# A change to a kernel

A Trainium2 kernel in raw Bass. Each change is traced through the code before it is run; then its result is given, and at the end why.

## The inputs

From the reference program:

~~~python
D_MODEL = 1024
BATCH = 1
SEQ = 128
DEPTH = 2
DEC_BATCH = 1
DEC_SEQ = 512
PAST_LEN = 128
GRID_W = 64
D_MIX = D_MODEL
D_ATTN = D_MIX // 2
D_CONV = D_MIX - D_ATTN
N_HEADS = 4
HEAD_DIM = D_ATTN // (2 * N_HEADS)
V_DIM = 2 * HEAD_DIM
CONV_W = 3
D_FF = 2816
ROPE_BASE = 10000.0
EPS = 1e-6
Q_BLOCK = 128
N_MOD = 6
D_IN = 3 * D_ATTN + 3 * D_CONV
SPLITS = (D_ATTN, 2 * D_ATTN, 3 * D_ATTN, 3 * D_ATTN + D_CONV, 3 * D_ATTN + 2 * D_CONV)
kernel_name = 'hybrid_diffattn_shortconv_dit_step'
_drawn_inputs = setup_inputs
def setup_inputs(seed: int = 0) -> dict:
    key = jax.random.key(seed)
    ks = jax.random.split(key, 24)
    f32 = jnp.float32
    nrm = lambda k, shape, s: jax.random.normal(k, shape, f32) * s
    return {
        'x_prompt': nrm(ks[0], (BATCH, SEQ, D_MODEL), 1.0),
        'x_sample': nrm(ks[1], (DEC_BATCH, DEC_SEQ, D_MODEL), 1.0),
        'cache_k': nrm(ks[2], (DEC_BATCH, DEPTH, PAST_LEN, N_HEADS, 2, HEAD_DIM), 1.0),
        'cache_v': nrm(ks[3], (DEC_BATCH, DEPTH, PAST_LEN, N_HEADS, V_DIM), 1.0),
        'c': nrm(ks[4], (DEC_BATCH, D_MODEL), 1.0),
        'c_ctx': nrm(ks[5], (D_MODEL,), 1.0),
        'w_mod': nrm(ks[6], (DEPTH, D_MODEL, N_MOD * D_MODEL), D_MODEL ** -0.5),
        'b_mod': nrm(ks[7], (DEPTH, N_MOD * D_MODEL), 0.02),
        'norm1_g': 1.0 + nrm(ks[8], (DEPTH, D_MODEL), 0.02),
        'w_in': nrm(ks[9], (DEPTH, D_MODEL, D_IN), D_MODEL ** -0.5),
        'q_norm_g': 1.0 + nrm(ks[10], (DEPTH, HEAD_DIM), 0.02),
        'k_norm_g': 1.0 + nrm(ks[11], (DEPTH, HEAD_DIM), 0.02),
        'lambda_q1': nrm(ks[12], (DEPTH, HEAD_DIM), 0.1),
        'lambda_k1': nrm(ks[13], (DEPTH, HEAD_DIM), 0.1),
        'lambda_q2': nrm(ks[14], (DEPTH, HEAD_DIM), 0.1),
        'lambda_k2': nrm(ks[15], (DEPTH, HEAD_DIM), 0.1),
        'subln_g': 1.0 + nrm(ks[16], (DEPTH, V_DIM), 0.02),
        'conv_w': nrm(ks[17], (DEPTH, CONV_W, D_CONV), CONV_W ** -0.5),
        'conv_norm_g': 1.0 + nrm(ks[18], (DEPTH, D_CONV), 0.02),
        'w_out': nrm(ks[19], (DEPTH, D_MIX, D_MODEL), D_MIX ** -0.5),
        'norm2_g': 1.0 + nrm(ks[20], (DEPTH, D_MODEL), 0.02),
        'w_up': nrm(ks[21], (DEPTH, D_MODEL, 2 * D_FF), D_MODEL ** -0.5),
        'ffn_conv_w': nrm(ks[22], (DEPTH, CONV_W, 2 * D_FF), CONV_W ** -0.5),
        'w_down': nrm(ks[23], (DEPTH, D_FF, D_MODEL), D_FF ** -0.5),
    }
def setup_inputs(seed=0):
    import zlib
    import numpy as np
    out = dict(_drawn_inputs(seed))
    spreads = {}
    factors = {'norm1_g': 2.932,
     'q_norm_g': 8.0,
     'lambda_q1': 3.171,
     'lambda_q2': 4.166,
     'lambda_k2': 5.615,
     'subln_g': 6.35,
     'conv_norm_g': 5.401,
     'norm2_g': 3.163}
    for name, (base, spread) in spreads.items():
        noise = np.random.default_rng([zlib.crc32(name.encode()), seed]).standard_normal(out[name].shape)
        drawn = base * np.exp(spread * noise) if base else spread * noise
        out[name] = __import__('jax').numpy.asarray(drawn.astype(out[name].dtype))
    for name, factor in factors.items():
        out[name] = (out[name] * factor).astype(out[name].dtype)
    return out
~~~

## The kernel

This version passes the check below. Parts that the changes do not touch are left out, as marked.

~~~python
import math
from contextlib import ExitStack
import concourse.bass as bass
import numpy as np
from concourse import mybir
F32 = mybir.dt.float32
F32R = mybir.dt.float32r
ALU = mybir.AluOpType
ACT = mybir.ActivationFunctionType
AX = mybir.AxisListType
ds = bass.ds
P = 128
D = 1024
KT = D // P
DEPTH = 2
SEQ, DEC, PAST = 128, 512, 128
NH, HD, VD = 4, 64, 128
D_ATTN = D_CONV = 512
D_IN = 3 * D_ATTN + 3 * D_CONV
FF = 2816
NMOD = 6
GRID_W = 64
EPS = 1e-6
SCALE = HD ** -0.5
T = 644
HALF = T // 2
C_PROMPT, C_SAMPLE = 1, 130
TOK_TILES = [C_PROMPT] + [C_SAMPLE + P * i for i in range(DEC // P)]
NT = len(TOK_TILES)
# ... lines 30 to 35 stand in the diff
UC = 256
SLOT = KT * UC
CHUNKS = [12, 10]
# ... lines 39 to 49 left out
NORM1, MIXN, NORM2 = NT * KT, 2 * 4, 2 * KT
# ... lines 51 to 68 left out
V_BMOD, V_N1, V_N2, V_CONV, V_CNG, V_SUB, V_FFN = 0, 48, 56, 64, 76, 80, 128
V_ROWS0 = 81
V_FT = 2 * FF // P
V_N = V_FFN + 3 * V_FT
ROUNDS = NH * NT
HALVES = 24
# ... lines 75 to 80 stand in the diff
                norm2_g, w_up, ffn_conv_w, w_down, ident_in, rope_in, y_prompt, y_sample, new_k, new_v):
    ctx = ExitStack()
    with ctx:
        def sb(name, shape, dt=F32, scope=None):
            return (scope or ctx).enter_context(nc.sbuf_tensor(name, shape, dt))
        def sem(name):
            return ctx.enter_context(nc.semaphore(name))
        x = sb("x", [P, KT, T])
        h_hi = sb("h_hi", [P, KT, T], F32R)
        h_lo = sb("h_lo", [P, KT, T], F32R)
# ... lines 91 to 99 stand in the diff
        junk = sb("junk", [P, VD])
        rope = sb("rope", [P, 2, 4, HD])
        rope_q = sb("rope_q", [P, 2, 2, 4, HD])
        vecs = sb("vecs", [P, DEPTH, V_N])
        vl = sb("vl", [P, V_N])
        modv = sb("modv", [P, NMOD, KT, 2])
        gain = sb("gain", [P, KT, 2])
# ... lines 107 to 114 left out
        eps = sb("eps", [P, 1])
# ... lines 116 to 127 left out
        y = sb("y", [P, 4, T], scope=mix)
# ... lines 129 to 132 left out
        kc = sb("kc", [P, D_ATTN], scope=prep)
        prep.close()
        stage = ExitStack()
        xin = sb("xin", [P, NT, D], scope=stage)
        stage.close()
# ... lines 138 to 144 stand in the diff
        mlp = ExitStack()
        g_hi = sb("g_hi", [P, CHUNKS[0] * T], F32R, scope=mlp)
        g_lo = sb("g_lo", [P, CHUNKS[0] * T], F32R, scope=mlp)
        ub = sb("ub", [P, 2, T], scope=mlp)
        cen = tmp
        gt = sb("gt", [P, T], scope=mlp)
# ... lines 151 to 157 left out
        ps = ctx.enter_context(nc.psum_tensor("ps", [P, 8, 512], F32))
        scores = ps[:, 2:5, :].rearrange("p b n -> p (b n)")
        probsT = ps[:, 5:7, :].rearrange("p b n -> p (b n)")
        tmp_t = tmp[:, :, :].rearrange("p a n -> p (a n)")[:, 0:KT * P].rearrange("p (k n) -> p k n", n=P)
        tmp_h = tmp[:, :, :].rearrange("p a (b n) -> p (a b) n", n=HALF)
        xf = x[:, :, :].rearrange("p t n -> p (t n)")
        mf = modv[:, :, :, :].rearrange("p v t s -> p (v t s)")
        raw_full = [sem("raw_full0"), sem("raw_full1")]
        hi_done = [sem("hi_done0"), sem("hi_done1")]
        split_full = [sem("split_full0"), sem("split_full1")]
        unit_done = [sem("unit_done0"), sem("unit_done1")]
        mod_used = sem("mod_used")
        row_read, modT_full, mod_ready = sem("row_read"), sem("modT_full"), sem("mod_ready")
        c_in, small_in, ffn_in, x_in, kv_in, out_done = (
            sem(s) for s in ("c_in", "small_in", "ffn_in", "x_in", "kv_in", "out_done"))
        bank3_first = sem("bank3_first")
        spacer = sem("spacer")
        sq_added, y_out = sem("sq_added"), sem("y_out")
        const_ready, silu_c, setup_full, setup_read = (sem("const_ready"), sem("silu_c"), sem("setup_full"),
                                                       sem("setup_read"))
        lam_ready, lam_exp, cT_ready = sem("lam_ready"), sem("lam_exp"), sem("cT_ready")
# ... lines 179 to 184 stand in the diff
                             "qkT_full", "qkT_read", "v_ready"))
        nk_out = sem("nk_out")
        conv_full, cg_read, xb_read = sem("conv_full"), sem("cg_read"), sem("xb_read")
        qk_full, max_ready, exp_done, a_ready, aT_full, aT_ready, pv_full, o_read = (
            sem(s) for s in ("qk_full", "max_ready", "exp_done", "a_ready", "aT_full", "aT_ready", "pv_full",
                             "o_read"))
        orms_ready, on_ready, oT_full, oT_hi, oT_read, mix_ready = (
            sem(s) for s in ("orms_ready", "on_ready", "oT_full", "oT_hi", "oT_read", "mix_ready"))
        out_full = sem("out_full")
        up_read, taps_ready, silu_ready, gm_ready, gh_ready, g_ready = (
            sem(s) for s in ("up_read", "taps_ready", "silu_ready", "gm_ready", "gh_ready", "g_ready"))
        dn_read = sem("dn_read")
        yT_full, yT_read = sem("yT_full"), sem("yT_read")
# ... lines 198 to 204 left out
        def apart(eng):
            eng.sem_inc(spacer, 1)
# ... lines 207 to 212 left out
        def _(sp):
            def load(b, src, t0, tiles, cols, width):
                hf = tiles // 2
                dst = raw[:, b, 0:tiles * width].rearrange("p (t n) -> p t n", n=width)
                for s in range(2):
                    sp.dma_start(dst[:, s * hf:(s + 1) * hf, :],
                                 src[:, ds(t0 + s * hf, hf), ds(cols, width)]).then_inc(raw_full[b], 16)
# ... lines 220 to 285 left out
        def _(pool):
# ... lines 287 to 290 left out
            with pool.Fori(0, DEPTH) as l:
                pool.wait_ge(stat_full, 3 * l + 1)
                pool.dma_start(kc[:, :], ck[:, ds(l, 1), :].rearrange("p a n -> p (a n)")).then_inc(kv_in, 16)
                pool.dma_start(v[:, 1, :], cv[:, ds(l, 1), :].rearrange("p a n -> p (a n)")).then_inc(kv_in, 16)
# ... lines 295 to 305 left out
        def _(pe):
            mm = nc.tensor.matmul
# ... lines 308 to 329 left out
            def mod_turn(l, h):
                if l is None:
                    pe.wait_ge(row_read, h + 1)
                else:
                    pe.wait_ge(row_read, MOD_LAYER_G * l + h + (MOD_PRE_G + 1))
                    apart(pe)
                for t in range(4):
                    ins = mm(ps[:, 7, 2 * t:2 * t + 2], mod_row[:, t * P:(t + 1) * P], sel[:, :],
                             start=True, stop=True)
                ins.then_inc(modT_full, 1)
            def stat(l, which):
                pe.wait_ge(ssq_ready, 3 * l + (1 + which))
# ... lines 342 to 351 stand in the diff
                for u in range(2):
                    mod_sum(None, h, u, u, 32 * (h + 1))
            def x_sample(ks):
                for k in ks:
# ... lines 356 to 358 left out
                    for t in range(4):
                        ins = nc.tensor.transpose(ps[:, bank, t * P:(t + 1) * P], xin[:, 1 + t, k * P:(k + 1) * P],
                                                  ident[:, :])
# ... lines 362 to 364 left out
            nc.tensor.transpose(ps[:, 0, 0:P], crow[:, :], ident[:, :]).then_inc(setup_full, 1)
# ... lines 366 to 381 left out
            mm(ps[:, 4, :], ones[0:1, :], brow[0:1, 0:512], start=True, stop=True).then_inc(setup_full, 1)
            mm(ps[:, 5, 0:256], ones[0:1, :], brow[0:1, 512:768], start=True, stop=True).then_inc(setup_full, 1)
# ... lines 384 to 390 left out
            mod_turn(None, 2)
            pre_sum(3)
# ... lines 393 to 398 stand in the diff
                    wl = w_lo[:, b, :].rearrange("p (t n) -> p t n", n=UC)
                    out = ps[:, t, c0:c0 + UC]
                    for k in range(KT):
                        if follow:
                            pe.wait_ge(h_ready, (NORM1 + NORM2) * l + (t * KT + k + 1))
                        mm(out, h_hi[:, k, col:col + P], wh[:, k, :], start=k == 0, stop=False)
                        mm(out, h_hi[:, k, col:col + P], wl[:, k, :], start=False, stop=False)
                        ins = mm(out, h_lo[:, k, col:col + P], wh[:, k, :], start=False, stop=k == KT - 1)
                    if t == NT - 1:
                        ins.then_inc(unit_done[b], 1)
                    elif signal:
                        ins.then_inc(qkv_full, 1)
                def pair_steps(h, b, t):
# ... lines 412 to 414 left out
                    elif t % 2:
                        slot = b if u == 0 else 1 - b
# ... lines 417 to 423 stand in the diff
                        pe.wait_ge(split_full[1], usable(l, 1))
# ... lines 425 to 436 stand in the diff
                        mod_turn(l, 0)
                    elif (b, t) == (0, 3):
# ... lines 439 to 444 stand in the diff
                        pe.wait_ge(qkv_read, 2 * NT * l + NT * p + (t + 1 - NT))
                        qkv_unit(0, t, 0, False)
# ... lines 447 to 450 left out
                        for s in range(4):
                            ins = nc.tensor.transpose(ps[:, 5 + t % 2, s * P:(s + 1) * P],
                                                      qn[:, t, s * P:(s + 1) * P], ident[:, :])
                        ins.then_inc(qkT_full, 1)
# ... lines 455 to 473 left out
                def qk_scores(i):
                    hd, t = divmod(i, NT)
# ... lines 476 to 479 left out
                    for s in range(2):
# ... lines 481 to 484 left out
                        for j, (a, e) in enumerate(parts):
                            if s and j:
                                pe.wait_ge(bank3_first, (ROUNDS - NH) * l + (hd * (NT - 1) + t))
# ... lines 488 to 503 left out
                def pv(i):
# ... lines 505 to 509 left out
                    tiles, hd = key_tiles(i), i // NT
# ... lines 511 to 515 left out
                for i in range(HALVES):
# ... lines 517 to 521 left out
                    if 2 <= i < ROUNDS + 2:
                        pv(i - 2)
                    if 1 <= i < ROUNDS + 1:
# ... lines 525 to 535 stand in the diff
                                  for half in (w_hi, w_lo))
                        out = ps[:, 2 * j + h, 0:HALF]
                        for k in range(k0, k1):
                            if n == 0 and j == 0 and k >= 4:
                                pe.wait_ge(mix_ready, MIXN * l + (4 * h + k - 3))
                            hh, hl = (part[:, k, h * HALF:(h + 1) * HALF] for part in (h_hi, h_lo))
                            mm(out, wh[:, k, :], hh, start=k == 0, stop=False)
                            mm(out, wh[:, k, :], hl, start=False, stop=False)
                            ins = mm(out, wl[:, k, :], hh, start=False, stop=k == KT - 1)
# ... lines 545 to 547 left out
                        r = mod_raw(2 * (n + 6) + u)
                        mod_sum(l, n + 6, u, r % 2, landed(l, r))
                    if n == 0:
# ... lines 551 to 560 stand in the diff
                            chain(0, h, 4)
                            chain(1, h, 4)
                        pair_sum(0)
# ... lines 564 to 581 left out
                def up_half(b, h, follow=False):
                    w = [[half[:, b, s * KT * P:(s + 1) * KT * P].rearrange("p (t n) -> p t n", n=P)
                          for s in range(2)] for half in (w_hi, w_lo)]
                    for k in range(KT):
                        if follow:
                            pe.wait_ge(h_ready, (NORM1 + NORM2) * l + (NORM1 + KT * h + k + 1))
                        hh, hl = (part[:, k, h * HALF:(h + 1) * HALF] for part in (h_hi, h_lo))
                        for s in range(2):
                            out = ps[:, 4 * b + 2 * s + h, 0:HALF]
                            mm(out, w[0][s][:, k, :], hh, start=k == 0, stop=False)
                            mm(out, w[0][s][:, k, :], hl, start=False, stop=False)
                            ins = mm(out, w[1][s][:, k, :], hh, start=False, stop=k == KT - 1)
                    if h:
                        ins.then_inc(unit_done[b], 1)
                def up_pair_sum(h, u):
                    r = mod_raw(2 * h + u)
# ... lines 598 to 605 stand in the diff
                up_half(0, 1, follow=True)
                for u in range(2):
                    up_pair_sum(11, u)
# ... lines 609 to 613 left out
                apart(pe)
                up_half(1, 1)
                for c in range(2):
# ... lines 617 to 644 left out
                    last = CHUNKS[c] - 2
                    pe.wait_ge(g_ready, 22 * l + (CH0[c] + last))
# ... lines 647 to 675 left out
        def _(act):
            A = nc.scalar.activation
            def rows(l, h):
                act.wait_ge(mod_used, 2 * h + 2 if l is None else MOD_LAYER * l + (MOD_PRE + 2 * h + 2))
                A(mod_row[:, :], ps[:, 7, :], ACT.Copy).then_inc(row_read, 1)
# ... lines 681 to 683 left out
            act.dma_start(ident[:, :], ident_in).then_inc(c_in, 16)
# ... lines 685 to 687 left out
            A(crow[:, :], crow[:, :], ACT.Silu).then_inc(silu_c, 1)
# ... lines 689 to 707 left out
            A(lam_s[:, :], lam_s[:, :], ACT.Exp).then_inc(lam_exp, 1)
            rows(None, 1)
            for k in range(KT):
# ... lines 711 to 715 left out
                elif k:
                    act.wait_ge(sq_added, k)
                A(sq[:, :], x[:, k, :], ACT.Square).then_inc(sq_ready, 1)
            rows(None, 3)
            with act.Fori(0, DEPTH) as l:
                def split_hi(n, i=None, size=SLOT):
                    b = n % 2
                    act.wait_ge(raw_full[b], at(landed(l, raw_of(n)), i, 32))
# ... lines 724 to 732 stand in the diff
                        ins = A(dst, src, ACT.Identity, bias=modv[:, vec, k, s:s + 1])
                    ins.then_inc(hh_ready, 1)
                split_hi(0)
                rms(0, 1.0 / D)
                for t in range(NT):
                    for k in range(KT):
                        norm_hi(t * KT, k, [(h_hi[:, k, TOK_TILES[t]:TOK_TILES[t] + P], tmp_t[:, k, :],
                                             TILE_SEQ[t])], 0)
# ... lines 741 to 744 left out
                def qk_copy(n):
# ... lines 746 to 750 left out
                    else:
                        t = n - 1 - NT
                        c0 = K_PROMPT if t == 0 else K_SAMPLE + (t - 1) * P
                        dst = kT[:, :, c0:c0 + P]
                    act.wait_ge(qkT_full, 11 * l + (n + 1))
                    A(dst, ps[:, bank, :].rearrange("p (s n) -> p s n", n=P), ACT.Copy).then_inc(qkT_read, 1)
                qk_copy(0)
                for p in range(3):
# ... lines 759 to 766 left out
                    for t in range(NT):
# ... lines 768 to 773 left out
                        if p == 2:
                            A(v[:, t + (t > 0), :], ps[:, t, :], ACT.Copy).then_inc(v_ready, 1)
                            continue
                        n = NT * p + t
                        A(sq[:, 0:D_ATTN], ps[:, t, :], ACT.Square).then_inc(qsq_ready, 1)
                        if n >= 2:
                            act.wait_ge(qk_ready, 2 * NT * l + (n - 1))
                        A(qraw[:, n % 2, :], ps[:, t, :], ACT.Copy).then_inc(qkv_read, 1)
# ... lines 782 to 785 left out
                for i in range(HALVES):
# ... lines 787 to 789 left out
                    if unit % 3 == 0:
# ... lines 791 to 796 left out
                        A(cgb[:, tile, h * HALF:(h + 1) * HALF], ps[:, h, 0:HALF], ACT.Copy).then_inc(cg_read, 1)
                    if 1 <= i < ROUNDS + 1:
                        w = P if (i - 1) % NT == 0 else N_KEY
                        act.wait_ge(aT_full, ROUNDS * l + i)
                        A(aT[:, 0:w], probsT[:, 0:w], ACT.Copy).then_inc(aT_ready, 1)
                    if i < ROUNDS:
# ... lines 803 to 807 left out
                        for s in range(2):
                            ins = A(probs[:, i % 2, s, 0:w], scores[:, s * N_KEY:s * N_KEY + w], ACT.Exp,
                                    bias=nbias[:, i % 2, s:s + 1], scale=SCALE,
                                    accum_out=sums[:, i % 2, s:s + 1])
                        ins.then_inc(exp_done, 1)
                    if 2 <= i < ROUNDS + 2:
                        r = i - 2
                        act.wait_ge(pv_full, ROUNDS * l + (r + 1))
                        A(o[:, r, :], ps[:, 7, 0:VD], ACT.Copy)
                        A(junk[:, :], ps[:, 7, 0:VD], ACT.Square, accum_out=ssq_o[:, r:r + 1]
                          ).then_inc(o_read, 1)
                        if r == ROUNDS - 1:
                            act.drain()
                            A(ssq_o[:, :], ssq_o[:, :], ACT.Sqrt, bias=eps[:, :], scale=1.0 / VD
                              ).then_inc(orms_ready, 1)
# ... lines 823 to 836 stand in the diff
                    kx = at(k % KT * T, i, 2 * T)
                    A(sq[:, :], xf[:, ds(kx, T)] if i is not None else xf[:, kx:kx + T], ACT.Square
                      ).then_inc(sq_ready, 1)
# ... lines 840 to 854 left out
                def up_post(c, b, i, j, nxt_size):
# ... lines 856 to 867 left out
                    A(cen[:, 0, :], cen[:, 0, :], ACT.Silu).then_inc(silu_ready, 1)
                    act.wait_ge(gm_ready, at(22 * l + (gate + 1), i, 2))
                    A(g_hi[:, j * T:(j + 1) * T] if i is None else g_hi[:, ds(i * (2 * T) + j * T, T)],
                      gt[:, :], ACT.Copy).then_inc(gh_ready, 1)
# ... lines 872 to 888 left out
            for j in range(2 * NT):
                act.wait_ge(yT_full, j + 1)
                kh, t = divmod(j, NT)
                A(xin[:, t, kh * 512:(kh + 1) * 512], ps[:, YT_BANKS[j], :], ACT.Copy).then_inc(yT_read, 1)
        @block.vector
        def _(dve):
            V = nc.vector
            def mod_post(l, h):
# ... lines 897 to 899 left out
                vec = h // 2 if l is None else (h // 2 + 2) % NMOD
                c0 = vec * KT + 4 * (h % 2)
                if l is None:
                    bias = vecs[:, 0, V_BMOD + c0:V_BMOD + c0 + 4]
                elif h < 8:
                    bias = vl[:, V_BMOD + c0:V_BMOD + c0 + 4]
                else:
                    bias = vecs[:, :, :].rearrange("p l n -> p (l n)")[
                        :, ds(((DEPTH - 1) - l) * V_N + (V_BMOD + c0), 4)]
                V.tensor_tensor(modv[:, vec, 4 * (h % 2):4 * (h % 2) + 4, :],
                                ps[:, 7, 0:8].rearrange("p (t s) -> p t s", s=2),
                                bias.unsqueeze(2).broadcast_to([P, 4, 2]), ALU.add).then_inc(mod_ready, 1)
            V.memset(crow[:, :], 0.0)
            dve.drain()
# ... lines 914 to 918 left out
            dve.drain()
# ... lines 920 to 934 left out
            dve.drain()
# ... lines 936 to 948 left out
            dve.drain()
# ... lines 950 to 955 left out
            dve.drain()
# ... lines 957 to 960 left out
            dve.drain()
# ... lines 962 to 965 left out
            def x_copies(ks):
                for k in ks:
                    dve.wait_ge(xT_full, k + 3)
                    V.tensor_copy(x[:, k, C_SAMPLE:C_SAMPLE + DEC], ps[:, (2 + k) % 5, :]).then_inc(xT_read, 1)
            def x_squares(ks):
                for k in ks:
                    dve.wait_ge(sq_ready, k + 1)
                    dve.drain()
                    V.tensor_tensor(ssq[:, :], ssq[:, :], sq[:, :], ALU.add).then_inc(
# ... lines 975 to 983 left out
            with dve.Fori(0, DEPTH) as l:
                def split_lo(n, i=None, size=SLOT):
                    b = n % 2
                    dve.wait_ge(hi_done[b], at(l * SPLIT_SLOT + (n // 2 + 1), i))
                    V.tensor_tensor(w_lo[:, b, 0:size], raw[:, b, 0:size], w_hi[:, b, 0:size].bitcast(F32),
                                    ALU.subtract).then_inc(split_full[b], 1)
                def gains(vec, gain_col):
# ... lines 991 to 1027 stand in the diff
                for a in range(2):
                    g4 = qkg_l[:, a, :].unsqueeze(1).broadcast_to([P, 4, HD])
                    V.tensor_tensor(rope_q[:, a, 0, :, :], rope[:, 0, :, :], g4, ALU.mult)
                    for m in range(2):
                        def member(ap, m):
                            return ap.rearrange("p (a m n) -> p a m n", m=2, n=16)[:, :, m, :]
                        V.tensor_tensor(member(rope_q[:, a, 1, :, :].rearrange("p t n -> p (t n)"), m),
                                        member(rope[:, 1, :, :].rearrange("p t n -> p (t n)"), m),
                                        g4.rearrange("p t (a m n) -> p t a m n", m=2, n=16)[:, :, :, 1 - m, :],
                                        ALU.mult)
                def groups(ap):
                    return ap.rearrange("p (g n) -> p g n", n=HD)
                for p in range(3):
# ... lines 1041 to 1043 left out
                    for t in range(NT if p < 2 else 0):
# ... lines 1045 to 1053 left out
                        dve.drain()
                        V.tensor_tensor(groups(q), groups(q),
                                        st8[:, n % 2, :].unsqueeze(2).broadcast_to([P, 8, HD]), ALU.mult)
                        dve.drain()
# ... lines 1058 to 1070 left out
                        dve.drain()
                        V.tensor_tensor(qn[:, t, :], rt[:, 0, :], rt[:, 1, :], ALU.add).then_inc(qk_ready, 1)
                    split_lo(2 * p + 3)
                mod_post(l, 5)
                for i in range(HALVES):
                    unit, tile, h = i // 4, (i % 4) // 2, i % 2
                    pair, kind = divmod(unit, 3)
                    if 1 <= i < ROUNDS + 1:
# ... lines 1079 to 1082 left out
                        dve.drain()
                        V.tensor_tensor(rec[:, r, 1:2], rec[:, r, 1:2], neglam_l[:, :], ALU.mult)
                        V.tensor_scalar(probs[:, r, 0, 0:w], probs[:, r, 0, 0:w], rec[:, r, 0:1], None, ALU.mult)
                        dve.drain()
                        V.scalar_tensor_tensor(out=probs[:, r, 0, 0:w], in0=probs[:, r, 1, 0:w],
                                               scalar=rec[:, r, 1:2], in1=probs[:, r, 0, 0:w], op0=ALU.mult,
                                               op1=ALU.add).then_inc(a_ready, 1)
                    if i == ROUNDS + 2:
                        dve.wait_ge(orms_ready, l + 1)
                        V.reciprocal(ssq_o[:, :], ssq_o[:, :])
                        dve.drain()
                        V.tensor_tensor(o[:, :, :], o[:, :, :],
                                        ssq_o[:, :].unsqueeze(2).broadcast_to([P, ROUNDS, VD]),
                                        ALU.mult).then_inc(on_ready, 1)
# ... lines 1097 to 1103 left out
                    if kind == 1:
                        dve.wait_ge(cg_read, 8 * l + (4 * pair + i % 4 + 1))
                        V.tensor_tensor(z[:, cols], ps[:, h, 0:HALF], z[:, cols], ALU.mult).then_inc(xb_read, 1)
                        if h:
# ... lines 1108 to 1110 left out
                            dve.drain()
                            V.tensor_scalar(tap[:, tile, :], z, cw(1), None, ALU.mult)
                            for j, off in ((0, 0), (2, 2)):
                                dve.drain()
# ... lines 1115 to 1117 left out
                            dve.drain()
                    elif kind == 2:
# ... lines 1120 to 1122 left out
                        if h:
                            dve.drain()
                            if k == 0:
                                V.tensor_tensor(ssq[:, :], y[:, k, :], y[:, k, :], ALU.mult)
                            else:
# ... lines 1128 to 1130 left out
                                dve.drain()
                                if k < 3:
                                    V.tensor_tensor(ssq[:, :], ssq[:, :], sq[:, :], ALU.add)
                                    dve.drain()
                    if i < ROUNDS:
                        w = P if i % NT == 0 else N_KEY
                        dve.wait_ge(qk_full, ROUNDS * l + (i + 1))
                        V.reduce_max(mx[:, i % 2, :],
                                     scores[:, 0:2 * N_KEY].rearrange("p (s n) -> p s n", s=2)[:, :, 0:w], AX.X)
                        dve.drain()
                        V.tensor_scalar(nbias[:, i % 2, :], mx[:, i % 2, :], -SCALE, None, ALU.mult
                                        ).then_inc(max_ready, 1)
                    if i % 4 == 0 and unit:
                        split_lo(C_U + unit + 1)
                for t in range(NT):
# ... lines 1146 to 1174 stand in the diff
                        g0 = (vec * KT + k) * 2 + s
                        gate = mf[:, g0:g0 + 1] if i is None else mf[:, ds(i * 4 + g0, 1)]
                        a = k * T + c0
                        xs = xf[:, a:a + n] if i is None else xf[:, ds(i * (2 * T) + a, n)]
                        ins = V.scalar_tensor_tensor(out=xs, in0=ps[:, bank + h, p0:p0 + n], scalar=gate, in1=xs,
                                                     op0=ALU.mult, op1=ALU.add)
                    ins.then_inc(signal, 1)
                def add_square(k, i, last):
                    dve.wait_ge(sq_ready, at(16 * l + (KT + k + 1), i, 2))
                    ins = V.tensor_tensor(ssq[:, :], ssq[:, :], sq[:, :], ALU.add)
                    if last:
                        ins.then_inc(ssq_ready, 1)
                    else:
                        dve.drain()
                V.memset(ssq[:, :], 0.0)
                for k in range(KT):
# ... lines 1191 to 1198 left out
                    if k < KT - 1:
                        add_square(k, None, k == KT - 2)
                    if k % 2 and k < KT - 1:
# ... lines 1202 to 1211 stand in the diff
                mod_post(l, 11)
                def up_post(c, b, i, j, nxt_size):
                    n, gate = UP_U[c] + j, CH0[c] + j
                    dve.wait_ge(up_read, at(22 * l + (gate + 3), i, 2))
                    for tap_i, off in ((0, 0), (2, 2)):
                        for s in range(2):
                            w = V_FFN + tap_i * V_FT + s * (V_FT // 2) + gate
                            ins = V.scalar_tensor_tensor(
                                out=cen[:, s, 1:T - 1], in0=ub[:, s, off:off + T - 2],
                                scalar=vl[:, w:w + 1] if i is None else vl[:, ds(i * 2 + w, 1)],
                                in1=cen[:, s, 1:T - 1], op0=ALU.mult, op1=ALU.add)
                        if tap_i == 0:
                            dve.drain()
# ... lines 1225 to 1227 left out
                    V.tensor_tensor(gt[:, :], cen[:, 0, :], cen[:, 1, :], ALU.mult).then_inc(gm_ready, 1)
# ... lines 1229 to 1231 left out
                    V.tensor_tensor(dst, gt[:, :], hi.bitcast(F32), ALU.subtract).then_inc(g_ready, 1)
                for c in range(2):
# ... lines 1234 to 1239 left out
                    if c:
                        V.memset(ssq[:, :], 0.0)
                        dve.drain()
# ... lines 1243 to 1263 left out
    both = np.stack([np.cos(ang), np.sin(ang) * sign]).astype(np.float32)
# ... lines 1265 to 1286 left out
~~~

## The check

Each version is built for the chip and then run in the instruction-level simulator with its race detector on. The run must end, and the outputs must be finite and agree with the reference within bounds. A version can fail by a data race, a semaphore race, a deadlock, NaN or inf, wrong values, a read of memory that it has not written, or a refusal by the build. The simulator fills memory that was never written with NaN and refuses most reads of bytes that still belong to an earlier tile.

## Change 1, to the kernel above

~~~diff
--- before.py
+++ after.py
@@ -30,6 +30,9 @@
 SEQS = [(C_PROMPT, SEQ, 0), (C_SAMPLE, DEC, 1)]
 PIECES = [(C_PROMPT, SEQ, 0, C_PROMPT, 0), (C_SAMPLE, HALF - C_SAMPLE, 0, C_SAMPLE, 1),
           (HALF, C_SAMPLE + DEC - HALF, 1, 0, 1)]
+TILE_CUTS = [(t, max(c0, h * HALF) - c0, min(c0 + P, (h + 1) * HALF) - max(c0, h * HALF), h, max(c0 - h * HALF, 0))
+             for t, c0 in enumerate(TOK_TILES) for h in range(2) if max(c0, h * HALF) < min(c0 + P, (h + 1) * HALF)]
+B_RMS, C_SUM = 5, 400
 N_KEY = PAST + DEC
 TILE_SEQ = [0] + [1] * (DEC // P)
 K_PROMPT, K_PAST, K_SAMPLE = 0, SEQ, SEQ + PAST
@@ -75,6 +78,7 @@
 N_SMALL = 15
 YT_BANKS = [2, 3, 6, 7, 0, 1, 4, 5, 2, 3]
 YT_WAITS = {0: 4, 4: 7, NT: KT}
+OT_BANKS = [2, 3, 4, 0, 1]
 LAM_INIT = [0.8 - 0.6 * math.exp(-0.3 * i) for i in range(DEPTH)]
 def hybrid_step(nc, x_prompt, x_sample, cache_k, cache_v, c_sample, c_ctx, w_mod, b_mod, norm1_g, w_in, q_norm_g,
                 k_norm_g, lambda_q1, lambda_k1, lambda_q2, lambda_k2, subln_g, conv_w, conv_norm_g, w_out,
@@ -91,9 +95,11 @@
         raw = sb("raw", [P, 2, SLOT])
         w_hi = sb("w_hi", [P, 2, SLOT], F32R)
         w_lo = sb("w_lo", [P, 2, SLOT], F32R)
-        rb = sb("rb", [P, T])
+        aT = sb("aT", [P, N_KEY])
+        rms5 = sb("rms5", [P, NT])
         ssq = sb("ssq", [P, T])
         sq = sb("sq", [P, T])
+        diag = sq
         tmp = sb("tmp", [P, 2, T])
         ident = sb("ident", [P, P])
         ones = sb("ones", [P, P])
@@ -138,7 +144,6 @@
         setup = ExitStack()
         att = ExitStack()
         probs = sb("probs", [P, 2, 2, N_KEY], scope=att)
-        aT = rb
         o = sb("o", [P, ROUNDS, VD], scope=att)
         att.close()
         mix.close()
@@ -179,6 +184,8 @@
         xT_full, xT_read = sem("xT_full"), sem("xT_read")
         x_ready, sq_ready, ssq_ready = sem("x_ready"), sem("sq_ready"), sem("ssq_ready")
         stat_full, rms_ready = sem("stat_full"), sem("rms_ready")
+        sum_ready = sem("sum_ready")
+        diag_ready, rb_full = sem("diag_ready"), sem("rb_full")
         tmp_ready, hh_ready, h_ready = sem("tmp_ready"), sem("hh_ready"), sem("h_ready")
         qkv_full, qkv_read, qsq_ready, qsum_ready, qrms_ready, qk_ready, qkT_full, qkT_read, v_ready = (
             sem(s) for s in ("qkv_full", "qkv_read", "qsq_ready", "qsum_ready", "qrms_ready", "qk_ready",
@@ -342,10 +349,19 @@
                 for last, part in enumerate((ssq, sq)):
                     if last and which != 1:
                         pe.wait_ge(sq_ready, 16 * l + KT * (1 + which // 2))
-                    for h in range(2):
-                        ins = mm(ps[:, h, 0:HALF], ones[:, :], part[:, h * HALF:(h + 1) * HALF],
-                                 start=not last, stop=bool(last))
+                    for t in range(NT):
+                        c0 = C_SUM + NT * last + t
+                        ins = mm(ps[:, B_RMS + 1, c0:c0 + 1], part[:, TOK_TILES[t]:TOK_TILES[t] + P], ones[:, 0:1],
+                                 start=True, stop=True)
                 ins.then_inc(stat_full, 1)
+            def spread(l, which):
+                for t, off, n, h, p0 in TILE_CUTS:
+                    if off == 0:
+                        pe.wait_ge(diag_ready, 3 * NT * l + (NT * which + t + 1))
+                    ins = mm(ps[:, B_RMS + h, p0:p0 + n], ones[:, :], diag[:, t * P + off:t * P + off + n],
+                             start=True, stop=True)
+                    if off + n == P:
+                        ins.then_inc(rb_full, 1)
             pe.sem_inc(unit_done[0], 1)
             pe.sem_inc(unit_done[1], 1)
             def pre_sum(h):
@@ -393,6 +409,7 @@
             mod_turn(None, 3)
             with pe.Fori(0, DEPTH) as l:
                 stat(l, 0)
+                spread(l, 0)
                 def qkv_unit(b, t, c0, signal, follow=False):
                     col = TOK_TILES[t]
                     wh = w_hi[:, b, :].rearrange("p (t n) -> p t n", n=UC)
@@ -417,7 +434,6 @@
                         r2 = mod_raw(4 + 2 * b + u) // 2
                         mod_sum(l, h, u, slot,
                                 l * (32 * RAW_SLOT) + (h - b) * 48 + (32 * (RAW_PRE + 1 + r2) - 96))
-                pe.wait_ge(rms_ready, 3 * l + 1)
                 pe.wait_ge(split_full[0], usable(l, 0))
                 for b, t in ((0, 0), (1, 0), (0, 1), (1, 1), (0, 2), (0, 3), (0, 4), (1, 2), (1, 3), (1, 4)):
                     if (b, t) == (1, 0):
@@ -425,12 +441,6 @@
                     qkv_unit(b, t, b * UC, b == 1, follow=b == 0)
                     if (b, t) == (1, 0):
                         mod_sum(l, 0, 0, 0, landed(l, mod_raw(0)))
-                    elif (b, t) == (0, 1):
-                        pe.wait_ge(kv_in, 32 * l + 32)
-                        for s in range(4):
-                            ins = nc.tensor.transpose(ps[:, 5, s * P:(s + 1) * P], kc[:, s * P:(s + 1) * P],
-                                                      ident[:, :])
-                        ins.then_inc(qkT_full, 1)
                     elif (b, t) == (1, 1):
                         mod_sum(l, 0, 1, 1, landed(l, mod_raw(1)))
                     elif (b, t) == (0, 2):
@@ -439,6 +449,11 @@
                         mod_sum(l, 1, 0, 0, landed(l, mod_raw(2)))
                     elif (b, t) == (0, 4):
                         mod_sum(l, 1, 1, 1, landed(l, mod_raw(3)))
+                        pe.wait_ge(kv_in, 32 * l + 32)
+                        for s in range(4):
+                            ins = nc.tensor.transpose(ps[:, 5, s * P:(s + 1) * P], kc[:, s * P:(s + 1) * P],
+                                                      ident[:, :])
+                        ins.then_inc(qkT_full, 1)
                 with pe.Fori(1, 3) as p:
                     pe.wait_ge(split_full[0], l * SPLIT_SLOT + 2 + p)
                     for t in range(NT):
@@ -525,11 +540,12 @@
                         transposes(i - 1)
                 pe.wait_ge(on_ready, l + 1)
                 for t in range(NT):
+                    if t == 3:
+                        stat(l, 1)
                     for hd in range(NH):
-                        ins = nc.tensor.transpose(ps[:, 2 + t, hd * P:(hd + 1) * P], o[:, hd * NT + t, :],
+                        ins = nc.tensor.transpose(ps[:, OT_BANKS[t], hd * P:(hd + 1) * P], o[:, hd * NT + t, :],
                                                   ident[:, :])
                     ins.then_inc(oT_full, 1)
-                stat(l, 1)
                 def out_unit(n, b):
                     def chain(j, h, k0=0, k1=KT):
                         wh, wl = (half[:, b, :].rearrange("p (t n) -> p t n", n=UC)[:, :, j * P:(j + 1) * P]
@@ -551,10 +567,9 @@
                         pe.wait_ge(x_ready, 16 * l + 8)
                         pe.wait_ge(oT_read, NT * l + 3)
                         chain(1, 0, 0, 4)
+                        spread(l, 1)
                         pe.wait_ge(oT_read, NT * l + NT)
                         chain(1, 1, 0, 4)
-                        pe.wait_ge(rms_ready, 3 * l + 2)
-                        apart(pe)
                         chain(0, 0, 0, 4)
                         chain(0, 1, 0, 4)
                         for h in range(2):
@@ -598,8 +613,8 @@
                     mod_sum(l, h, u, r % 2, landed(l, r))
                 up_pair_sum(10, 0)
                 up_pair_sum(10, 1)
+                spread(l, 2)
                 pe.wait_ge(split_full[0], usable(l, UP_U[0]))
-                pe.wait_ge(rms_ready, 3 * l + 3)
                 pe.wait_ge(up_read, 22 * l + 1)
                 up_half(0, 0, follow=True)
                 mod_turn(l, 10)
@@ -724,9 +739,8 @@
                     act.wait_ge(unit_done[b], at(l * SPLIT_SLOT + (n // 2 + 1), i))
                     A(w_hi[:, b, 0:size], raw[:, b, 0:size], ACT.Copy).then_inc(hi_done[b], 1)
                 def rms(which, scale):
-                    act.wait_ge(stat_full, 3 * l + (1 + which))
-                    A(rb[:, :].rearrange("p (h n) -> p h n", h=2), ps[:, 0:2, 0:HALF], ACT.Sqrt,
-                      bias=eps[:, :], scale=scale).then_inc(rms_ready, 1)
+                    act.wait_ge(sum_ready, 3 * l + (1 + which))
+                    A(rms5[:, :], rms5[:, :], ACT.Sqrt, bias=eps[:, :], scale=scale).then_inc(rms_ready, 1)
                 def norm_hi(base, k, dst_src, vec):
                     act.wait_ge(tmp_ready, NORMED * l + (base + k + 1))
                     for dst, src, s in dst_src:
@@ -823,14 +837,17 @@
                 for t in range(NT):
                     c0 = TOK_TILES[t]
                     act.wait_ge(oT_full, NT * l + (t + 1))
-                    A(h_hi[:, 0:4, c0:c0 + P], ps[:, 2 + t, :].rearrange("p (s n) -> p s n", n=P), ACT.Copy,
+                    A(h_hi[:, 0:4, c0:c0 + P], ps[:, OT_BANKS[t], :].rearrange("p (s n) -> p s n", n=P), ACT.Copy,
                       scale=vl[:, V_SUB:V_SUB + 1]).then_inc(oT_hi, 1)
                     if t == 2:
                         rms(1, 1.0 / D_CONV)
                 for h in range(2):
                     for k in range(4):
                         act.wait_ge(tmp_ready, NORMED * l + (NORM1 + 4 * h + k + 1))
-                        A(h_hi[:, 4 + k, h * HALF:(h + 1) * HALF], tmp_h[:, k, :], ACT.Copy).then_inc(hh_ready, 1)
+                        for c0, n, hf, p0, s in PIECES:
+                            if hf == h:
+                                ins = A(h_hi[:, 4 + k, c0:c0 + n], tmp_h[:, k, p0:p0 + n], ACT.Copy)
+                        ins.then_inc(hh_ready, 1)
                 split_hi(C_U + 7)
                 def square(k, i=None):
                     act.wait_ge(x_ready, at(16 * l + (KT + k + 1), i, 2))
@@ -991,37 +1008,51 @@
                     V.scalar_tensor_tensor(out=gain[:, :, :], in0=modv[:, vec + 1, :, :], scalar=1.0,
                                            in1=vl[:, gain_col:gain_col + KT].unsqueeze(2).broadcast_to([P, KT, 2]),
                                            op0=ALU.add, op1=ALU.mult)
-                def norm_part(vec, base, c0, n, slots, segs):
-                    V.reciprocal(rb[:, c0:c0 + n], rb[:, c0:c0 + n])
+                def reciprocals(which, meanwhile=None):
+                    dve.wait_ge(stat_full, 3 * l + (1 + which))
+                    V.tensor_reduce(rms5[:, :], ps[:, B_RMS + 1, C_SUM:C_SUM + 2 * NT].rearrange(
+                        "p (a t) -> p t a", a=2), axis=AX.X, op=ALU.add).then_inc(sum_ready, 1)
+                    if meanwhile:
+                        meanwhile()
+                    dve.wait_ge(rms_ready, 3 * l + (1 + which))
+                    V.reciprocal(rms5[:, :], rms5[:, :])
                     dve.drain()
+                    for t in range(NT):
+                        V.tensor_scalar(diag[:, t * P:(t + 1) * P], ident[:, :], rms5[:, t:t + 1], None, ALU.mult
+                                        ).then_inc(diag_ready, 1)
+                def norm_part(which, vec, base, t, slots, segs):
+                    dve.wait_ge(rb_full, 3 * NT * l + (NT * which + t + 1))
+                    apart(dve)
                     count = slots.shape[1]
                     for i in range(KT + LAG):
                         if i < KT:
                             if i >= count:
                                 dve.drain()
-                            for c, m, p0, s in segs:
+                            for c, m, p0, s, h, ph in segs:
                                 ins = V.scalar_tensor_tensor(
                                     out=slots[:, i % count, p0:p0 + m], in0=x[:, i, c:c + m],
-                                    scalar=gain[:, i, s:s + 1], in1=rb[:, c:c + m], op0=ALU.mult, op1=ALU.mult)
+                                    scalar=gain[:, i, s:s + 1], in1=ps[:, B_RMS + h, ph:ph + m], op0=ALU.mult,
+                                    op1=ALU.mult)
                             ins.then_inc(tmp_ready, 1)
                         if i >= LAG:
                             k = i - LAG
                             dve.wait_ge(hh_ready, NORMED * l + (base + k + 1))
-                            for c, m, p0, s in segs:
+                            for c, m, p0, s, h, ph in segs:
                                 ins = V.scalar_tensor_tensor(
                                     out=h_lo[:, k, c:c + m], in0=slots[:, k % count, p0:p0 + m],
                                     scalar=modv[:, vec, k, s:s + 1], in1=h_hi[:, k, c:c + m].bitcast(F32),
                                     op0=ALU.add, op1=ALU.subtract)
                             ins.then_inc(h_ready, 1)
+                    dve.drain()
                 V.tensor_copy(vl[:, :], vecs[:, :, :].rearrange("p l n -> p (l n)")[:, ds(l * V_N, V_N)])
                 V.tensor_copy(qkg_l[:, :, :], qkg[:, :, ds(l, 1), :].rearrange("p a l n -> p a (l n)"))
                 V.tensor_copy(neglam_l[:, :], neglam[:, ds(l, 1)])
                 dve.drain()
                 gains(0, V_N1)
-                split_lo(0)
-                dve.wait_ge(rms_ready, 3 * l + 1)
+                reciprocals(0, lambda: split_lo(0))
                 for t in range(NT):
-                    norm_part(0, t * KT, TOK_TILES[t], P, tmp_t, [(TOK_TILES[t], P, 0, TILE_SEQ[t])])
+                    norm_part(0, 0, t * KT, 2 if t < 2 else 4, tmp_t, [(TOK_TILES[t] + off, n, off, TILE_SEQ[t], h, p0)
+                                                       for tile, off, n, h, p0 in TILE_CUTS if tile == t])
                     if t == 0:
                         split_lo(1)
                 mod_post(l, 0)
@@ -1146,29 +1177,32 @@
                     c0 = TOK_TILES[t]
                     dve.wait_ge(oT_hi, NT * l + (t + 1))
                     V.scalar_tensor_tensor(out=h_lo[:, 0:4, c0:c0 + P],
-                                           in0=ps[:, 2 + t, :].rearrange("p (s n) -> p s n", n=P),
+                                           in0=ps[:, OT_BANKS[t], :].rearrange("p (s n) -> p s n", n=P),
                                            scalar=vl[:, V_SUB:V_SUB + 1],
                                            in1=h_hi[:, 0:4, c0:c0 + P].bitcast(F32),
                                            op0=ALU.mult, op1=ALU.subtract).then_inc(oT_read, 1)
-                dve.wait_ge(rms_ready, 3 * l + 2)
+                    if t == 2:
+                        reciprocals(1)
                 for h in range(2):
-                    V.reciprocal(rb[:, h * HALF:(h + 1) * HALF], rb[:, h * HALF:(h + 1) * HALF])
-                    dve.drain()
-                    for a, e in (((0, 1), (C_SAMPLE - 1, C_SAMPLE)) if h == 0 else ((T - 2, T),)):
-                        V.memset(rb[:, a:e], 0.0)
-                    dve.drain()
+                    dve.wait_ge(rb_full, 3 * NT * l + (NT + (NT if h else 3)))
+                    apart(dve)
+                    segs = [(c0, n, p0) for c0, n, hf, p0, s in PIECES if hf == h]
                     for i in range(4 + LAG):
                         if i < 4:
-                            V.scalar_tensor_tensor(out=tmp_h[:, i, :], in0=y[:, i, h * HALF:(h + 1) * HALF],
-                                                   scalar=vl[:, V_CNG + i:V_CNG + i + 1],
-                                                   in1=rb[:, h * HALF:(h + 1) * HALF],
-                                                   op0=ALU.mult, op1=ALU.mult).then_inc(tmp_ready, 1)
+                            for c0, n, p0 in segs:
+                                ins = V.scalar_tensor_tensor(out=tmp_h[:, i, p0:p0 + n], in0=y[:, i, c0:c0 + n],
+                                                             scalar=vl[:, V_CNG + i:V_CNG + i + 1],
+                                                             in1=ps[:, B_RMS + h, p0:p0 + n],
+                                                             op0=ALU.mult, op1=ALU.mult)
+                            ins.then_inc(tmp_ready, 1)
                         if i >= LAG:
                             k = i - LAG
                             dve.wait_ge(hh_ready, NORMED * l + (NORM1 + 4 * h + k + 1))
-                            V.tensor_tensor(h_lo[:, 4 + k, h * HALF:(h + 1) * HALF], tmp_h[:, k, :],
-                                            h_hi[:, 4 + k, h * HALF:(h + 1) * HALF].bitcast(F32), ALU.subtract
-                                            ).then_inc(mix_ready, 1)
+                            for c0, n, p0 in segs:
+                                ins = V.tensor_tensor(h_lo[:, 4 + k, c0:c0 + n], tmp_h[:, k, p0:p0 + n],
+                                                      h_hi[:, 4 + k, c0:c0 + n].bitcast(F32), ALU.subtract)
+                            ins.then_inc(mix_ready, 1)
+                    dve.drain()
                 split_lo(C_U + 7)
                 def add_to_x(bank, vec, k, i, signal):
                     for c0, n, h, p0, s in PIECES:
@@ -1202,10 +1236,10 @@
                         split_lo(n + 2)
                 mod_post(l, 9)
                 gains(3, V_N2)
-                dve.wait_ge(rms_ready, 3 * l + 3)
+                reciprocals(2)
                 for h in range(2):
-                    norm_part(3, NORM1 + MIXN + KT * h, h * HALF, HALF, tmp_h,
-                              [(c0, n, p0, s) for c0, n, hf, p0, s in PIECES if hf == h])
+                    norm_part(2, 3, NORM1 + MIXN + KT * h, 2 + 2 * h, tmp_h,
+                              [(c0, n, p0, s, h, p0) for c0, n, hf, p0, s in PIECES if hf == h])
                     if h == 0:
                         mod_post(l, 10)
                 split_lo(UP_U[0] + 1)
~~~

### Trace

**Step 1. Hunks in order.**
- Constants: `TILE_CUTS`, `B_RMS, C_SUM = 5, 400`, `OT_BANKS = [2, 3, 4, 0, 1]`.
- Tiles: `rb` goes; `aT` becomes its own [P, 640], `rms5` [P, 5] is new, `diag = sq`.
- Semaphores: `sum_ready`, `diag_ready`, `rb_full`.
- `stat` writes one-column sums to bank 6, columns 400 to 409. New `spread` writes banks 5 and 6.
- PE: `spread(l, 0)` after `stat(l, 0)`; `rms_ready` waits dropped; the kc transposes go from (0,1) to (0,4).
- PE: `stat(l, 1)` moves to t == 3 of the o transposes; `spread(l, 1)` enters out unit 0; `spread(l, 2)` precedes the up unit.
- ACT: `rms` works on `rms5`; oT banks change; the conv `h_hi` copy follows `PIECES`.
- DVE: `reciprocals` is new; `norm_part` and the conv norm read PSUM; the gap memsets go.

**Step 2. Cuts and arithmetic.** HALF is 322 and the tiles start at 1, 130, 258, 386, 514. The cuts (t, off, n, h, p0) are (0,0,128,0,1), (1,0,128,0,130), (2,0,64,0,258), (2,64,64,1,0), (3,0,128,1,64), (4,0,128,1,192). The highest column is 319, clear of 400.
`part[:, TOK_TILES[t]:...]` is stationary and `ones[:, 0:1]` moving, so token sums land on partitions. The reduce over `"p (a t) -> p t a"` adds the ssq and sq columns. Sqrt, reciprocal and `ident` times `rms5[:, t:t + 1]` give a diagonal; `ones` against it broadcasts the value to every partition. The mathematics equals the old row. Each matmul is `start=True, stop=True`; a later start in the bank clears bits, not data, as the Trainium skill's PSUM page states, and nothing accumulates there.

**Step 3. Counts.** `spread` waits on `diag_ready` at off == 0 and increments `rb_full` at off + n == P: five of each per call. Targets 15l + 5·which + t + 1 match three calls per layer. For which = 1, l = 1, t = 0 that is 21, after 15 + 5 earlier ones. `sum_ready`, `stat_full` and `rms_ready` rise three per layer.

**Step 4. Can DVE read a bank that PE is writing?** For `norm_part(0, ...)` the argument is `2 if t < 2 else 4`, so tiles 0 and 1 wait for three completions. By then bank 5 is finished, tile 2's first piece included, and PE writes only bank 6. Tiles 2 to 4 wait for five. `2 + 2 * h` does the same for norm2, and `NT if h else 3` for the conv norm. All bank overlaps inside the broadcast are excluded.

**Step 5. Who next writes banks 5 and 6?** After norm1 it is kc, bank 5, now behind `qkv_unit(0, 4, ..., follow=True)`. Its last wait is `h_ready` at the 40th count, incremented by DVE behind its last PSUM read. At the old place (0,1) tiles 2 to 4 would still have been reading.
In the mix, the chains use `2 * j + h`, banks 0 to 3; the next printed user of bank 6 is the stat after the out residual. For norm2, `up_half(1, ...)` takes 4 to 7, but only after `up_half(0, 1, follow=True)` has waited for all sixteen `h_ready` of both halves.

**Step 6. Dropped `rms_ready` waits on PE.** They protected banks 0 and 1 from a rewrite while ACT read the statistics. Those now sit in bank 6. At layer start `stat` waits for the last square, which follows the x updates, hence the earlier bank reads. In out unit 0, banks 0 and 1 now hold oT tiles 3 and 4; `oT_read` at NT·l + NT precedes `chain(1, 1)` and both `chain(0, ...)`. `chain(1, 0)` overwrites bank 2 after three reads, covering tile 0, and needs columns 0 to 321, tiles 0 to 2. Transposes 3 and 4 into banks 0 and 1 follow `stat(l, 1)`, whose `ssq_ready` comes after DVE's convolution reads.

**Step 7. Does `diag = sq` lose data?** DVE writes diag after `stat_full`, so PE has finished reading ssq and sq. The next ACT writer after norm1 is `A(sq[:, 0:D_ATTN], ps[:, t, :], ACT.Square)`, which reads the product of (1, 0), issued behind `spread`; matmuls complete in program order. In the mix, `square` waits for `x_ready` past 16l + 8, which comes only after out chains that follow `spread(l, 1)`. After norm2, the down squares follow likewise. sq is 644 wide and diag uses 640.

**Step 8. Deadlock around the mix.** PE transposes 0 to 2, then does stat. ACT copies 0 to 2, then waits on `sum_ready`. DVE stores `h_lo` 0 to 2, then waits on `stat_full`, reduces, and waits on `rms_ready`. Every wait points to something already reachable. PE then transposes 3 and 4 and reaches `spread(l, 1)`, which needs only diag. `oT_read` at NT comes after diag on DVE. The split of out unit 0 is `split_lo(C_U + unit + 1)` at unit 5, C_U + 6, before the mix; C_U + 7 belongs to unit 1. No cycle.

**Step 9. Deadlock around kc.** `qk_copy(0)` on ACT now waits until PE has passed (0, 4). Meanwhile `mod_turn(l, 0)` waits for `row_read`, so ACT's `rows(l, 0)` must stand before `qk_copy(0)`. Lines 741 to 744, just before it, and 759 to 766, after it, are left out. DVE's `mod_post(l, 0)` sits directly behind the norm loop, which suggests the former place, but no printed line proves it. This stays a residual risk. At layer start, `split_lo(0)` runs between the reduce and the `rms_ready` wait; ACT's `split_hi(0)` precedes `rms`, so that pair closes.

**Step 10. Gap columns 0, 129, 642, 643.** Previously zeroed `rb` wrote zeros into `h_hi[:, 4:8]` and `h_lo` gaps; now `PIECES` skips them, while the chains and `up_half` read whole halves. Are these bytes ever written? For k = 0 to 3 the attention copies and both norms skip gaps in the old code too, and `up_half` read them, so a setup clear of at least those must exist. Whether it covers all eight k is in left-out lines. Nothing printed writes the gaps otherwise; a clear over the whole KT range would be sufficient, since no later write touches them.

**Step 11. Legality and hazards.** Each new `scalar_tensor_tensor` has one PSUM tensor and one SBUF tensor. The reciprocal is drained before `rms5` serves as a pointer scalar, as the Vector page's warning on same-engine reads demands. ACT's in-place Sqrt is ordered by `sum_ready`, and DVE by `rms_ready`. `tmp_h` gaps are no longer read: both the ACT copy and the `h_lo` subtraction follow the same pieces. The final `dve.drain()` separates slot reuse, and `hh_ready` orders ACT's reads. SBUF growth is 2560 + 20 − 2576 = 4 bytes before padding. `apart` only raises `spacer`, on which no printed line waits.

**Step 12. Weighing.** No printed line gives a fault. The riskiest new access is DVE reading the broadcast in bank 5 near the kc transposes; the `h_ready` waits of unit (0, 4) close it. What remains open is the setup clear of the gaps for k = 4 to 7 and the place of `rows(l, 0)`. The forecast is a pass, with these two as the doubts.

Verdict before the run: it passes the check (chance of passing: 75 in 100).

### Result

The version passed the check.

## Why change 1 passed

A near version failed with a data race:

~~~text
PsumBankConflict: PSUM bank conflict (core 0): DVE READ(ps) and the earlier PE WRITE(ps) both use PSUM bank 5, partitions 0-31, and nothing orders them: the earlier instruction is PE instruction #142 and engine DVE is only synchronized with PE instructions through #140.
Prior Instruction I-1131 :  PE Matmult wait:S[diag_ready]>=R[PE_tmp_1128] out=[dt.float32@ps_set+2818:[[4096, 128], [1, 64]]] in=[dt.float32@sq_set+256:[[644, 128], [1, 64]], dt.float32@ones_set:[[128, 128], [1, 128]]] start_tensor_calc=True stop_tensor_calc=True tile_size=(128, 128) tile_position=(0, 0) 
[cut]
~~~

From that version to this one:

~~~diff
--- before.py
+++ after.py
@@ -1052,5 +1052,5 @@
                 reciprocals(0, lambda: split_lo(0))
                 for t in range(NT):
-                    norm_part(0, 0, t * KT, t, tmp_t, [(TOK_TILES[t] + off, n, off, TILE_SEQ[t], h, p0)
+                    norm_part(0, 0, t * KT, 2 if t < 2 else 4, tmp_t, [(TOK_TILES[t] + off, n, off, TILE_SEQ[t], h, p0)
                                                        for tile, off, n, h, p0 in TILE_CUTS if tile == t])
                     if t == 0:
~~~

The easiest place to break is the gap between one tile's broadcast and the next. `spread` writes tiles 0, 1 and the first 64 columns of tile 2 into PSUM bank 5, while `norm_part` on DVE reads bank 5 as `in1`. Waiting only for the tile about to be read is too little. The PSUM page forbids two engines in one bank and quadrant at the same time, even at different columns.

The near version passed `t`, so tile 0 waited for `rb_full` at 15l + 1. Its message shows PE writing `ps_set+2818`. Since 2818 − 2560 = 258, that is bank 5, column 258, 64 columns, with diag read from 256: tile 2's first piece. DVE was synchronized only through PE #140, and the write is #142. The message names neither the matmul #140 nor the tile being read. Tile 0 waited for 15l + 1 and tile 1 for 15l + 2, and both waits fall short of tile 2's first piece.

The passing line, `2 if t < 2 else 4`, makes tiles 0 and 1 wait for three completions. The third comes from tile 2's second piece, in bank 6, so bank 5 is finished; matmuls complete in program order. Tiles 2 to 4 wait for all five. Norm2's `2 + 2 * h` and the conv norm's `NT if h else 3` follow the same rule. Hardware: not run.

The trace in hindsight. The forecast was right. Step 4 decided it: it recounts three and five completions and sees that PE then writes only bank 6, exactly what the near version lacked. Step 12 instead ranked the kc transposes as riskiest, a different bank 5 risk that step 5 had closed.

Step 2 is false in "The highest column is 319": the cut (2, 0, 64, 0, 258) ends at column 321 in bank 5; 319 is the top of bank 6, where the sums start at 400, so the conclusion stands. Step 5's "tiles 2 to 4 would still have been reading" is too wide for the bank of the kc transposes: tiles 3 and 4 read only bank 6, so in bank 5 only the read of tile 2's first piece was at stake.

Steps 9 and 10 rested on left-out lines. For the simulator the pass settles both: `rows(l, 0)` causes no deadlock, and the gap columns of `h_hi` and `h_lo` cause no failure.

To carry over. When a per-tile signal releases a PSUM read while the producer still writes later tiles, check that the wait covers the last write into that bank that does not itself wait for the read, not merely the tile being read.
